# A change to a kernel

A Trainium2 kernel in Tile. Each change is traced through the code before it is run; then its result is given, and at the end why.

## The inputs

From the reference program:

~~~python
D_MODEL = 1024
BATCH = 1
SEQ = 512
DEPTH = 1
GRID_W = 64
CTX_LEN = 256
EPS = 1e-6
GLA_HEADS = 4
GLA_DK = D_MODEL // 2 // GLA_HEADS
GLA_DV = D_MODEL // GLA_HEADS
GLA_QK = GLA_HEADS * GLA_DK
GLA_V = GLA_HEADS * GLA_DV
GLA_RANK = 16
GLA_TAU = 16.0
GLA_CHUNK = 64
SSM_INNER = 2 * D_MODEL
SSM_HEADDIM = 64
SSM_HEADS = SSM_INNER // SSM_HEADDIM
SSM_GROUPS = 4
SSM_HPG = SSM_HEADS // SSM_GROUPS
SSM_STATE = 128
SSM_BC = SSM_GROUPS * SSM_STATE
SSM_CONV = 4
CONV_LEFT = 2
SSM_CONV_DIM = SSM_INNER + 2 * SSM_BC
SSM_CHUNK = 128
D_FF = ((8 * D_MODEL // 3 + 255) // 256) * 256
IN_WIDTHS = (GLA_QK, GLA_QK, GLA_V, GLA_V, GLA_RANK, GLA_RANK,
             SSM_INNER, SSM_INNER, SSM_BC, SSM_BC, SSM_HEADS, SSM_HEADS,
             D_MODEL, D_MODEL)
D_IN = sum(IN_WIDTHS)
_first_inputs = first_inputs
_narrow_inputs = first_inputs
DEPTH_2 = 2
HEAD_DIM = 64
A_GROUPS = 4
A_WIDTH = A_GROUPS * HEAD_DIM
A_CHUNK = 128
B_HEADS = 4
B_WIDTH = B_HEADS * HEAD_DIM
def setup_inputs(seed=0):
    out = dict(first_inputs(seed))
    for name, value in second_inputs(seed + 1).items():
        if name != "x":
            out[name + "_2"] = value
    return out
def setup_inputs(seed=0):
    import zlib
    import numpy as np
    out = dict(_drawn_inputs(seed))
    spreads = {}
    factors = {}
    for name, (base, spread) in spreads.items():
        noise = np.random.default_rng([zlib.crc32(name.encode()), seed]).standard_normal(out[name].shape)
        drawn = base * np.exp(spread * noise) if base else spread * noise
        out[name] = __import__('jax').numpy.asarray(drawn.astype(out[name].dtype))
    for name, factor in factors.items():
        out[name] = (out[name] * factor).astype(out[name].dtype)
    return out
~~~

## The kernel

This version passes the check below. Parts that the changes do not touch are left out, as marked.

~~~python
from contextlib import ExitStack, nullcontext
import numpy as np
import concourse.bass as bass
import concourse.tile as tile
from concourse import mybir
F32 = mybir.dt.float32
F32R = mybir.dt.float32r
BF = mybir.dt.bfloat16
I32 = mybir.dt.int32
AF = mybir.ActivationFunctionType
OP = mybir.AluOpType
PSUM = bass.MemoryType.PSUM
DRAM = bass.MemoryType.DRAM
P = 128
D = 1024
S = 512
CTX = 256
NK = D // P
FF = 2816
NF = FF // P
EPS = 1e-6
LN_EPS = 1e-5
ALPHA = 4.0 ** 0.25
_WIDTHS = [512, 512, 1024, 1024, 16, 16, 2048, 2048, 512, 512, 32, 32, 1024, 1024]
_NAMES = ["q", "k", "v", "r", "lrf", "lrb", "z", "xs", "bm", "cm", "dtf", "dtb", "ga", "gb"]
def _feat(w, nc=1):
    K, C = w.shape
    n = 128 * nc
    return np.ascontiguousarray(w.reshape(K // P, P, C // n, n).transpose(2, 1, 0, 3).reshape(C // n, P, K // P * n))
def _tok(w, kk, n):
    K, C = w.shape
    return np.ascontiguousarray(
        w.reshape(K // (P * kk), kk, P, C // n, n).transpose(3, 0, 2, 1, 4).reshape(C // n, K // (P * kk), P, kk * n))
def _col(v):
    return np.asarray(v).reshape(-1, P).T
def _pad(a, rows):
    a = np.asarray(a)
    return np.concatenate([a, np.zeros((rows - a.shape[0],) + a.shape[1:], a.dtype)], 0)
class _Pack:
    def __init__(self):
        self.at, self.parts, self.n = {}, [], 0
    def add(self, name, a):
        a = np.ascontiguousarray(a, dtype=np.float32)
        assert a.shape[0] == P and a.ndim == 2, (name, a.shape)
        self.at[name] = (self.n, a.shape[1])
        self.parts.append(a)
        self.n += a.shape[1]
def prep(x):
    A = {}
    g = {k: np.asarray(v) for k, v in x.items()}
    w_in = g["w_in"][0]
    off, at = 0, {}
    for n, w in zip(_NAMES, _WIDTHS):
        at[n] = (off, w)
        off += w
    def cols(n, a=0, b=None):
        o, w = at[n]
        return w_in[:, o + a:o + (w if b is None else b)]
# ... lines 59 to 175 left out
    def __init__(self, *t):
        self.t = t
    def __getitem__(self, i):
        return self.t[i // 2][:, (i % 2) * 256:(i % 2) * 256 + 256]
def build(tc, I, out, at, dbg=None, stop=None):
    nc = tc.nc
    V, SC, G, PE = nc.vector, nc.scalar, nc.gpsimd, nc.tensor
    M_, A_, S_ = OP.mult, OP.add, OP.subtract
    es = ExitStack()
    cp = es.enter_context(tc.tile_pool(name="cp", bufs=1))
    wp = es.enter_context(tc.tile_pool(name="wp", bufs=3))
    dp = es.enter_context(tc.tile_pool(name="dp", bufs=1, space=DRAM))
    cnt = [0]
    pools = []
    def nm(s):
        cnt[0] += 1
        return f"{s}_{cnt[0]}"
    class phase:
        def __init__(self, name):
            self.name = name
        def __enter__(self):
            self.es = ExitStack()
            pools.append(self.es.enter_context(tc.tile_pool(name=self.name, bufs=1)))
            return pools[-1]
        def __exit__(self, *a):
            pools.pop()
            return self.es.__exit__(*a)
    pending, last, recent = {}, {}, [None]
    nosync = mybir.DependencyInfo(mybir.DependencyClass.NoSync, mybir.DependencyReason.DATA)
    def new(pool, shape, dt, tag, bufs):
        t = pool.tile(shape, dt, tag=tag, bufs=bufs, name=nm(tag))
        pending[t.tensor.name] = (id(pool), tag)
        return t
    def note(o, ins):
        key = pending.pop(o.tensor.name, None)
        if key is not None:
            if key in last:
                tc.add_manual_dep(ins.ins, last[key].name, nosync, reason="slot order")
            last[key] = ins.ins
        recent[0] = ins.ins.name
        return ins
    def T(shape, tag, bufs=1, dt=F32, pool=None):
        return new(pool or pools[-1], shape, dt, tag, bufs)
    def W(tag, bufs=1, n=512, pool=None):
        return T([P, n], tag, bufs, F32, pool)
    banks = []
    class psum:
        def __init__(self, **tags):
            self.tags = tags
            assert sum(tags.values()) <= 8
        def __enter__(self):
            self.es = ExitStack()
            self.pool = self.es.enter_context(tc.tile_pool(name=nm("ps"), bufs=1, space=PSUM))
            banks.append(self)
        def __exit__(self, *a):
            banks.pop()
            return self.es.__exit__(*a)
    def PS(tag="sm"):
        return new(banks[-1].pool, [P, 512], F32, tag, banks[-1].tags[tag])
    def act(o, i, f, bias=0.0, scale=1.0, acc=None):
        ins = SC.activation(o, i, f, bias=bias, scale=scale, **({"accum_out": acc} if acc is not None else {}))
        note(o, ins)
        if acc is not None:
            note(acc, ins)
    def copy(o, i, scale=1.0):
        note(o, SC.activation(o, i, AF.Copy, scale=scale))
    def tt(o, a, b, op, e=V):
        note(o, e.tensor_tensor(o, a, b, op=op))
    def ts(o, a, s1, s2, op0, op1=None, e=V):
        if op1 is None:
            note(o, e.tensor_scalar(o, a, s1, None, op0=op0))
        else:
            note(o, e.tensor_scalar(o, a, s1, s2, op0=op0, op1=op1))
    def stt(o, a, s, b, op0, op1, e=V):
        note(o, e.scalar_tensor_tensor(o, a, s, b, op0=op0, op1=op1))
    def mm(o, l, r, st, sp):
        return note(o, PE.matmul(o, l, r, start=st, stop=sp))
    def load(o, i):
        return note(o, nc.sync.dma_start(o, i))
    def memset(o, v):
        return note(o, V.memset(o, v))
    def recip(o, i):
        note(o, V.reciprocal(o, i))
    def scan(o, d0, d1):
        note(o, V.tensor_tensor_scan(o, d0, d1, 0.0, op0=M_, op1=A_))
    C = cp.tile([P, I["cols"].shape[1]], F32, name="C")
    load(C, I["cols"])
    KC = cp.tile([P, I["consts"].shape[1]], F32, name="KC")
    def col(n, a=0, b=None):
        o, w = at[1][n]
        return C[:, o + a:o + (w if b is None else b)]
    def con(n):
        o, w = at[3][n]
        return KC[:, o:o + w]
    ones_b = cp.tile([P, 2], BF, name="ones_b")
    memset(ones_b, 1.0)
    mhalf = cp.tile([P, 1], F32, name="mhalf")
    memset(mhalf, -0.5)
    def rsq(a):
        tt(a, a, mhalf.to_broadcast(list(a.shape)), OP.pow, e=G)
    ident = con("ident")
    def tr(o, i):
        p = i.shape[0]
        note(o, PE.transpose(o, i, ident[:p, :p]))
    def wload(src, n=1024):
        raw = new(wp, [P, n], F32, "wr", 3)
        i = load(raw, src)
        if late[0]:
            tc.add_manual_dep(i.ins, late[0], nosync, reason="not before")
        return raw
    late = [None]
    spare = [False]
    def feed(src, n=1024, soon=True, gate=None, e=V):
        with tc.high_priority() if soon else nullcontext():
            raw = wload(src, n)
            if gate is not None:
                r2 = raw.rearrange("p (k c) -> p k c", k=2)
                tt(r2, r2, gate[:, None, :].to_broadcast([P, 2, 512]), M_, e=G)
            hi = new(wp, [P, n], F32R, "wh", 4)
            lo = new(wp, [P, n], F32R, "wl", 4)
            if spare[0]:
                ts(hi, raw, 1.0, None, M_)
                tt(lo, raw, hi.bitcast(F32), S_, e=G)
            else:
                copy(hi, raw)
                tt(lo, raw, hi.bitcast(F32), S_, e=e)
        return hi, lo
    def split(src, hl):
        copy(hl[0], src)
        tt(hl[1], src, hl[0].bitcast(F32), S_)
    PACE = (3, 3, 3, 3, 5, 4, 4, 1)
    pace = []
    def mm3(o, L, R, st, sp):
        first = mm(o, L[0], R[0], st, False)
        if pace:
            tc.add_manual_dep(first.ins, pace.pop(0), nosync, reason="pace")
        mm(o, L[0], R[1], False, False)
        mm(o, L[1], R[0], False, sp)
    def tap(n, a):
        if dbg is not None and n in dbg:
            load(dbg[n], a)
    def c4(a, nch=4):
        return a.rearrange("p (c t) -> p c t", c=nch)
# ... lines 319 to 331 left out
    def row_T(rows, k):
        p = PS()
        for t in range(len(rows)):
            tr(p[:, t * P:(t + 1) * P], rows[t][k // 4][:, (k % 4) * P:(k % 4) * P + P])
        return p
    qp = es.enter_context(tc.tile_pool(name="qp", bufs=1))
    def cond_col(src, bias, cc, k0, plus, tag, as_row):
        r = None if as_row else qp.tile([P, NK], F32, name=tag)
        d = dp.tile([1, D], F32, name=tag + "d") if as_row else None
        sums, accs = [], []
        prev = recent[0]
        def late(i):
            tc.add_manual_dep(i.ins, prev, nosync, reason="not before")
        for j in range(2):
            acc = W("cacc", NC[0])
            accs.append(acc)
            late(memset(acc, 0.0))
            load(acc[0:1], bias[:, k0 + 512 * j:k0 + 512 * j + 512])
# ... lines 350 to 355 left out
            for i in range(2):
                copy(s2[:, i], acc)
                tt(s3 if i else acc, acc, s2[:, i], S_, e=G)
            sums.append([s2[:, 0], s2[:, 1], s3])
        yield None
        for j in range(2):
            p = PS("dtr" if "dtr" in banks[-1].tags else "o2")
            if as_row:
                for i, a in enumerate(sums[j]):
                    mm(p[0:1], ones_b[:, 0:1], a, i == 0, i == 2)
                copy(accs[j][0:1], p[0:1])
                load(d[:, 512 * j:512 * j + 512], accs[j][0:1])
                continue
            for k in range(4):
                for i, a in enumerate(sums[j]):
                    mm(p[:, k:k + 1], a[:, k * P:(k + 1) * P], ones_b[:, 0:1], i == 0, i == 2)
            ts(r[:, 4 * j:4 * j + 4], p[:, :4], plus, None, A_)
        yield d.to_broadcast([P, D]) if as_row else r
    def silu_cols(src, tag):
        c1, th = qp.tile([P, NK], F32, name=tag), qp.tile([P, NK], F32, name=tag + "t")
        act(th, src, AF.Tanh, scale=0.5)
        stt(th, th, 1.0, src, A_, M_)
        ts(c1, th, 0.5, None, M_)
        return [c1[:, k:k + 1] for k in range(NK)]
    def to_row(c, scale, name):
        p = PS("dtr")
        tr(p[:NK, :P], c)
        t = W("ar")[:NK, :P]
        copy(t, p[:NK, :P], scale=scale)
        d = dp.tile([NK, P], F32, name=name + "d")
        load(d, t)
        return d.rearrange("k p -> (k p)")[None, :].to_broadcast([P, D])
    def row(d, tag, bufs=1):
        r = W(tag, bufs, 1024)
        load(r, d)
        return r
    Cl = [qp.tile([P, I["cols0"].shape[1]], F32, name=f"C{l}") for l in range(2)]
    def lcol(l, n, a=0, b=None):
        o, w = at[2][n]
        return Cl[l][:, o + a:o + (w if b is None else b)]
    def cond_loads(b):
        prev, ws = recent[0], []
        for hf in range(2):
            ws.append(W("wa", 2, 2048))
            tc.add_manual_dep(load(ws[hf], I["wa"][b, hf]).ins, prev, nosync, reason="not before")
        return ws
    def cond_block(r, b, ws):
        pr = PS("dtr")
        for hf, w in enumerate(ws):
            for kk in range(4):
                mm(pr[32 * kk:32 * kk + 32], cs[:, 4 * hf + kk], w[:, kk * 512:kk * 512 + 512], hf == 0, hf == 1)
        t = W("ar")
        copy(t, pr)
        p = PS("dtr")
        for i in range(4):
            tr(p[:, i * P:(i + 1) * P], t[:, i * P:(i + 1) * P])
        note(r, V.tensor_reduce(r, p.rearrange("p (i a j) -> p i j a", i=4, a=4)[:, :, 0], axis=mybir.AxisListType.X, op=A_))
        stt(r, r, 1.0 if b in (4, 5) else 0.0, col("ba_r", 4 * b, 4 * b + 4), A_, A_)
    def conditions():
        ws = cond_loads(0)
        for i, n in enumerate(("g1", "sh2", "sc2", "g2")):
            r = qp.tile([P, NK], F32, name=f"m{n}-1")
# ... lines 418 to 425 left out
        for l in range(2):
            for i, n in enumerate(("sh1", "sc1", "g1", "sh2", "sc2", "g2")):
                for r in cond_col(I[f"w2a{l}"], I[f"b2a{l}"], cc2, 1024 * i, 1.0 if n[:2] == "sc" else 0.0, f"m{n}{l}",
                                  n[0] == "g"):
                    if r is not None:
                        mod[l, n] = r
                    yield
    mod = {}
    parts = conditions()
    NC = [2, 4]
    def more(n):
        for _ in range(n):
            next(parts, None)
    hs = ExitStack()
    pe1 = ExitStack()
    ap = es.enter_context(tc.tile_pool(name="ap", bufs=1))
    pe1.enter_context(psum(acc=4, dtr=1, sm=3))
    hp = hs.enter_context(tc.tile_pool(name="hp", bufs=1))
    cs = hp.tile([P, NK, 32], F32, name="cs")
    hT = [[T([P, S], "act", 25, F32R, ap) for i in range(2)] for k in range(NK)]
    RT = 1
    hC = []
    for k in range(NK):
        t = T([P, S], "act", 25, F32R, ap)
        hC.append([t[:, :CTX], t[:, CTX:]])
    with phase("start"):
        memset(cs, 0.0)
# ... lines 453 to 462 left out
        def wa_load(b, hf):
            wa[b, hf] = W("wa", 3, 2048)
            late[0] = load(wa[b, hf], I["wa1"][b, hf]).ins.name
        wa_load(0, 0)
        wa_load(0, 1)
        for name, n in (("x", S), ("ctx", CTX)):
# ... lines 469 to 471 left out
            if name == "x":
                load(KC, I["consts"])
                first = [feed(s_, soon=False) for s_ in (I["w_lr"], I["w_qk"][0, 0], I["w_qk"][0, 1])]
        for name, n in (("x", S), ("ctx", CTX)):
            for t in range(0, n // P, RT):
# ... lines 477 to 482 left out
        for b in range(4):
# ... lines 484 to 498 left out
            def c2(a):
                return a[:, ks][:, :, None].to_broadcast([P, 2, 2])
# ... lines 501 to 518 left out
            for k in (2 * b, 2 * b + 1):
                for n, w in enumerate(first):
                    w = [a[:, k * P:(k + 1) * P] for a in w]
                    for i, j in ((0, 0), (0, 1), (1, 0)):
                        st, sp = k == 0 and i + j == 0, k == NK - 1 and i == 1
                        mm(pl[n], w[i], hT[k][j], st, sp)
                        if n != 1:
                            o = 128 * n
                            mm(pc[:, o:o + CTX], w[i], hC[k][j], st and n == 0, sp and n == 2)
        pc = (pc[:, :CTX], None, pc[:, CTX:])
        for l in range(2):
            load(Cl[l], I[f"cols{l}"])
    cc2 = silu_cols(lcol(0, "c"), "cc2")
    def ftile(src, ctx=False):
        w_ = feed(src)
        pl = PS("acc")
        pc = PS("acc") if ctx else None
        for k in range(NK):
            w = [a[:, k * P:(k + 1) * P] for a in w_]
            for i, j in ((0, 0), (0, 1), (1, 0)):
                st, sp = k == 0 and i + j == 0, k == NK - 1 and i == 1
                mm(pl, w[i], hT[k][j], st, sp)
                if ctx:
                    mm(pc[:, :CTX], w[i], hC[k][j], st, sp)
        return pl, pc
    def ttile(srcs, ctx=False):
        pl = [PS("acc"), PS("acc")]
        pc = PS("acc") if ctx else None
        for u in range(2):
            w_ = feed(srcs[u])
            for t in range(6 if ctx else 4):
                o = (pl[t // 2] if t < 4 else pc)[:, (t % 2) * 256:(t % 2) * 256 + 256]
                for kk in range(4):
# ... lines 552 to 554 left out
                    mm3(o, [a[:, tok:tok + P] for a in h], [a[:, kk * 256:(kk + 1) * 256] for a in w_],
                        k == 0 and t % 2 == 0, k == NK - 1 and t % 2 == 1)
        return pl, pc
    R = 64
    sp_oa = dp.tile([NK, P, S], F32, name="sp_oa")
    sp_ob = dp.tile([2 * NK, P, S], F32, name="sp_ob")
    sp_ga = dp.tile([NK, P, S], F32, name="sp_ga")
    sp_gb = dp.tile([NK, P, S], F32, name="sp_gb")
    sp_yb = dp.tile([NK, P, S], F32, name="sp_yb")
    NE, NL = 2, 1
    NH = 1
    NG = 7
    MS = (1, 2, 2, 2)
    GT0 = (0, 0, 0, 0)
    GT1 = (2, 2, 2, 0)
    def gate_tile(src, dst):
        pg, _ = ftile(src)
        t = W("evd", NE, pool=hp)
        act(t, pg, AF.Tanh, scale=0.5)
        load(dst, t)
    def load_T(src):
        r = []
        for k in range(NK):
            t = W("evl", NL, pool=hp)
            load(t, src[k])
            hl = [T([P, S], "act", 25, F32R, ap) for _ in range(2)]
            split(t, hl)
            r.append(hl)
        return r
    def gemm_T(src, rhs, tag="acc"):
        w_ = feed(src)
        p = PS(tag)
        for k in range(NK):
            mm3(p, [a[:, k * P:(k + 1) * P] for a in w_], rhs[k], k == 0, k == NK - 1)
        return p
    def spill(dst, p, tag="evs", bufs=1, scale=1.0):
        t = W(tag, bufs, pool=hp)
        copy(t, p, scale=scale)
        load(dst, t)
    def gla_B(h):
        a = T([P, 2 * (S + CTX)], "ga")
        parts = [(d, ctx, a[:, d * (S + CTX) + ctx * S:d * (S + CTX) + (S + CTX if ctx else S)])
                 for d in range(2) for ctx in (False, True)]
        m = []
        for d, ctx, v in parts:
# ... lines 600 to 603 left out
            act(v, p[:, :n], AF.Abs, bias=bias)
            m.append(T([P, n // P, 129], f"B{d}{int(ctx)}", 2))
            memset(m[-1][:, :, 0:1], 0.0)
            ts(m[-1][:, :, 1:129], c4(p[:, :n], n // P), bias, 0.0, A_, OP.min)
# ... lines 608 to 614 left out
        return m[0], m[2], m[1], m[3]
    def gla_dense(h, first=None):
        d = {}
        pq = first[0] if first else ftile(I["w_qk"][h, 0])[0]
        d["q"] = W("q", 2)
        copy(d["q"], pq, scale=float(P) ** -0.5)
        pk, pkc = first[1:] if first else ftile(I["w_qk"][h, 1], ctx=True)
        d["k"] = W("k", 2)
        copy(d["k"], pk)
# ... lines 624 to 630 left out
    def gla_gate(h, d):
        rp, _ = ttile(I["w_r"][h])
        d["g"] = _Rows(W("g0"), W("g1"))
        for i in range(2):
            t = d["g"].t[i]
            act(t, rp[i], AF.Tanh, scale=0.5)
            stt(t, t, 1.0, rp[i], A_, M_)
    def gla_scan(h, d):
# ... lines 639 to 647 left out
        def decayed(dirn, ctx):
            n, nch = (CTX, 2) if ctx else (S, 4)
            e = W("ex", 2)[:, :n]
            if dirn == 0:
                B = Cf if ctx else Bf
                tt(c4(e, nch), B[:, :, 128:129].to_broadcast([P, nch, P]), B[:, :, 1:129], S_)
                act(e, e, AF.Exp, scale=1 / 16)
            else:
                B = Cb if ctx else Bb
# ... lines 657 to 664 left out
        def state(kt, c, vv):
            p = PS()
            mm(p[:, :256], kt[:, c * P:(c + 1) * P], vv[c], True, True)
            return p[:, :256]
# ... lines 669 to 675 left out
        stt(Sb[3], u1, e128[:, 10:11], state(kt, 0, d["vc"]), M_, A_)
        kt = decayed(0, False)
        for c in range(3):
            stt(Sf[c + 1], Sf[c], e128[:, c:c + 1], state(kt, c, v), M_, A_)
        kt = decayed(1, False)
        for c in (3, 2, 1):
            stt(Sb[c - 1], Sb[c], e128[:, 4 + c:5 + c], state(kt, c, v), M_, A_)
# ... lines 683 to 690 left out
            def halves(a):
                return a.rearrange("p c (b w t) -> p c b w t", w=2, t=m)
# ... lines 693 to 720 left out
        on = _Rows(W("on0"), W("on1"))
        for hf in range(2):
            po = PS()
            for cc in range(2):
                c = 2 * hf + cc
                sl = slice(c * P, (c + 1) * P)
                o = po[:, cc * 256:(cc + 1) * 256]
                mm(o, att[:, sl], v[c], True, False)
                mm(o, qf[:, sl], Sf[c], False, False)
                mm(o, qb[:, sl], Sb[c], False, True)
            ss = T([P, 2], "ss", 2)
            for cc in range(2):
# ... lines 733 to 744 left out
    def ssd_steps():
# ... lines 746 to 749 left out
        for n, o, nch in ((S, 0, 4), (CTX, S, 2)):
# ... lines 751 to 782 left out
            if nch == 4:
# ... lines 784 to 789 left out
                for c2 in range(2):
                    pt = PS()
                    for cc in range(2):
                        for i, a_ in enumerate((X, d3, it, w)):
                            tr(pt[:, (cc * 4 + i) * R:(cc * 4 + i + 1) * R], a_[:, 2 * c2 + cc])
                    copy(TM[:, 2 * c2:2 * c2 + 2].rearrange("p a b c -> p (a b c)"), pt)
# ... lines 796 to 805 left out
    sp_A = dp.tile([R, 516], F32, name="sp_A")
    sp_e = dp.tile([R, 6], F32, name="sp_e")
    TM = hp.tile([P, 4, 4, R], F32, name="TM")
    TC = hp.tile([P, 2, R], F32, name="TC")
    EA = hp.tile([P, R, 6], F32, name="EA")
    dsk = hp.tile([P, 32], F32, name="dsk")
    cwh = hp.tile([P, 24, 4], F32, name="cwh")
    cbh = hp.tile([P, 24], F32, name="cbh")
    with phase("gla"):
# ... lines 815 to 835 left out
        load(rm, I["rm"])
        lv = {m: lvm[:, i] for i, m in enumerate((64, 32, 16, 8, 4, 2, 1))}
        ssd_steps()
        spare[0] = True
        B = gla_B(0)
        gates = iter([(I["w_ga"][j], sp_ga[j]) for j in range(NK)] + [(I["w_gb"][j], sp_gb[j]) for j in range(NG)])
        for h in range(4):
# ... lines 843 to 847 left out
            if h < 3:
                B = gla_B(h + 1)
# ... lines 850 to 852 left out
        for g_ in gates:
            gate_tile(*g_)
    spare[0] = False
    if stop == "gla":
        hs.close()
# ... lines 858 to 865 left out
    def hb(a, n=8):
        return a[:, :, None].to_broadcast([P, n, 64])
    def h8(a):
        return a.rearrange("p (h w) -> p h w", w=64)
# ... lines 870 to 882 left out
    def transposed(o, i, nch):
        pt = PS("dtr")
        for c in range(nch):
            tr(pt[:, c * P:(c + 1) * P], i[:, c * P:(c + 1) * P])
        copy(o, c4(pt[:, :nch * P], nch))
    def ssd_dense(g):
        d = {}
        U = I["w_bcx"][g]
# ... lines 891 to 925 left out
    def ssd_z(g, d):
        d["sz"] = T([P, 4, 512], "sz")
        for j in range(2):
            pl, _ = ttile(I["w_z"][2 * g + j])
            for b in range(2):
                th = W("th", 2)
                act(th, pl[b], AF.Tanh, scale=0.5)
                stt(d["sz"][:, 2 * b:2 * b + 2, j * 256:(j + 1) * 256], th.rearrange("p (t w) -> p t w", t=2), 1.0,
                    pl[b].rearrange("p (t w) -> p t w", t=2), A_, M_)
    def ssd_scan(g, d):
# ... lines 936 to 941 left out
        before = mL.bitcast(I32)[:, None, :].to_broadcast([P, 4, P])
        def step(c, rows, St, tag, bufs):
            w = W("w")
            tt(h8(w), h8(d["xh"][:, c]), hb(TM[:, c, 3, rows]), M_, e=G)
            p = PS()
            mm(p, d["bt"][:, c * P:(c + 1) * P], w, True, True)
            n = W(tag, bufs)
            tt(h8(n), h8(St), hb(EA[:, rows, c]), M_)
            tt(n, n, p, A_)
            return n
# ... lines 952 to 956 left out
        for c in range(4):
# ... lines 958 to 992 left out
                Sf = step(c, f8, Sf, "Sf", 2)
            ss = T([P, 1], "ss1", 2)
            sq = T([P, 512], "sq", 1, BF)
            act(sq, a1, AF.Square, acc=ss)
            ts(ss, ss, 1.0 / 512, 4 * EPS, M_, A_)
            rsq(ss)
            act(a1, a1, AF.Identity, scale=ss)
            ons.append(a1)
        for i in range(4):
            pt = PS()
            for c in range(4):
                tr(pt[:, c * P:(c + 1) * P], ons[c][:, i * P:(i + 1) * P])
            spill(sp_ob[4 * g + i], pt, scale=col("snw", 4 * g + i, 4 * g + i + 1))
    with phase("ssd"):
        mL = T([P, P], "mL")
        load(mL, I["mL"])
        for g in range(4):
            d = ssd_dense(g)
            if g == 0:
                for j in range(NG, NG + NH):
                    gate_tile(I["w_gb"][j], sp_gb[j])
            more(MS[g])
            ssd_z(g, d)
            ssd_scan(g, d)
        more(8 - sum(MS))
        for j in range(NG + NH, NK):
            gate_tile(I["w_gb"][j], sp_gb[j])
        oa = load_T(sp_oa)
        for j in range(NK):
            p = gemm_T(I["w_pa"][j], oa)
            t, u = W("evd", NE, pool=hp), W("evd", NE, pool=hp)
            load(t, sp_ga[j])
            stt(u, t, 1.0, p, A_, M_)
            load(sp_ga[j], u)
        ob = load_T(sp_ob[:NK])
        for j in range(NK):
            spill(sp_yb[j], gemm_T(I["w_pb"][0, j], ob), "evd", NE)
        ob = load_T(sp_ob[NK:])
    if stop == "ssd":
        hs.close()
        pe1.close()
        with phase("tap"):
            for i in range(16):
                t = W("t")
                load(t, sp_ob[i])
                tap(f"ob{i}", t)
        es.close()
        return
    hs.close()
    pe1.close()
    es.enter_context(psum(acc=2, sm=2, tp=1, o=1, ab=1, o2=1))
    bp = es.enter_context(tc.tile_pool(name="bp", bufs=1))
    pools.append(bp)
    B0, B1, B2 = ("tp", "o", "ab", "o2"), ("acc", "acc", "sm", "sm"), ("acc", "acc", "ab", "o2")
    def pair(tag="act"):
        return [T([P, S], tag, *((25, F32R, ap) if tag == "act" else (16, F32R, bp))) for _ in range(2)]
    def f32slot():
        return T([P, S], "act", 25, F32, ap)
    def aslot(dt):
        return T([P, S], "act", 25, dt, ap)
    def fslot(dt=F32):
        return T([P, S], "f", 8, dt)
    x = [[W("x", 8) for _ in range(2)] for _ in range(4)]
    K2 = T([P, I["consts2"].shape[1]], "K2")
    def con2(n):
        o, w = at[4][n]
        return K2[:, o:o + w]
    def tok(a, t):
        return [b[:, t * P:(t + 1) * P] for b in a]
    def gemm_R(src, lhs, use, tags, gate=None):
        nu = len(lhs) // 2
        for n in range(2):
            b = [PS(g) for g in tags[n]]
            for u in range(nu):
                w_ = feed(src[n, u], gate=None if gate is None else gate[:, n * 512:(n + 1) * 512])
                for t in range(4):
                    for kk in range(2):
                        mm3(b[t], lhs[2 * u + kk](t), [a[:, kk * 512:kk * 512 + 512] for a in w_],
                            u == 0 and kk == 0, u == nu - 1 and kk == 1)
            for t in range(4):
                use(t, n, b[t])
    def by_tok(pairs):
        return [lambda t, a=a: tok(a, t) for a in pairs]
    def add_gated(g, e=G):
        def use(t, n, p):
            u = W("gx", 2)
            tt(u, p, g[:, n * 512:(n + 1) * 512], M_)
            tt(x[t][n], x[t][n], u, A_, e=e)
        return use
    def add_scaled(g):
        def use(t, n, p):
            u = W("gx", 2)
            tt(u, p, g[:, n * 512:(n + 1) * 512], M_)
            stt(x[t][n], x[t][n], ALPHA, u, M_, A_)
        return use
    def plus(t, n, p):
        tt(x[t][n], x[t][n], p, A_)
    def plus_scaled(t, n, p):
        stt(x[t][n], x[t][n], ALPHA, p, M_, A_)
    def fold(g, b, sc, sh):
        s_ = T([P, NK], "fs")
        tt(s_, g, sc, M_)
        if b is None:
            return s_, sh
        t_ = T([P, NK], "ft")
        tt(t_, b, sc, M_)
        tt(t_, t_, sh, A_)
        return s_, t_
    def rms_rows(t, e=EPS):
        ss = T([P, 2], "ss2", 2)
        for j in range(2):
            sq = W("ro")
            act(sq, x[t][j], AF.Square, acc=ss[:, j:j + 1])
        rs = T([P, 1], "rs1", 2)
        tt(rs, ss[:, 0:1], ss[:, 1:2], A_)
        ts(rs, rs, 1.0 / D, e, M_, A_)
        rsq(rs)
        return rs
    def rms_first(t):
        rs = rms_rows(t)
        r = []
        for n in range(2):
            r.append(f32slot())
            ts(r[n], x[t][n], rs, None, M_)
        return r
    def rms_last(t):
        rs = rms_rows(t)
        for n in range(2):
            ts(x[t][n], x[t][n], rs, None, M_)
        return x[t]
    def ln_stats(t):
        st = T([P, 2, 6], "bst", 2)
        for n in range(2):
            note(st, V.bn_stats(st[:, n], x[t][n]))
        mv = T([P, 2], "bmv", 2)
        note(mv, V.bn_aggr(mv, st))
        rs = T([P, 1], "brs", 2)
        ts(rs, mv[:, 1:2], LN_EPS, None, A_)
        rsq(rs)
        return mv, rs
    def ln_rows(t):
        mv, rs = ln_stats(t)
        mr = T([P, 1], "bmr", 2)
        ts(mr, mv[:, 0:1], rs, -1.0, M_, M_)
        act(x[t][1], x[t][1], AF.Identity, bias=mr, scale=rs)
        ts(x[t][0], x[t][0], mv[:, 0:1], rs, S_, M_)
        return x[t]
    class Cat:
        def __init__(self, t):
            self.t = t
        def __getitem__(self, i):
            c = i[1]
            return self.t[c.start // 512][:, c.start % 512:c.start % 512 + c.stop - c.start]
    class First:
        def __init__(self, srcs, slot, n):
            self.srcs, self.slot, self.n = srcs, slot, n
        def load(self):
            self.w = []
            for i, s in enumerate(self.srcs):
                if i >= self.n:
                    self.w.append(feed(s, soon=False))
                    continue
                raw = wload(s)
                hl = [[self.slot(F32R) for _ in range(2)] for _ in range(2)]
                for j in range(2):
                    split(raw[:, j * 512:j * 512 + 512], [a[j] for a in hl])
                self.w.append([Cat(a) for a in hl])
        def half(self, hh, i):
            if i == 0:
                self.p = [PS(g) for g in ("acc", "acc", "sm")]
            for w_, p in zip(self.w, self.p):
                for k in range(NK):
                    o = slice(i * 256, i * 256 + 256)
                    mm3(p[:, o], [a[:, k * P:(k + 1) * P] for a in w_], [a[:, o] for a in hh[k]],
                        k == 0 and i == 0, k == NK - 1 and i == 1)
    def fold_tile(hh, rows, s_, t_, t, tags):
        o = slice(t * P, t * P + P)
        for i in range(2):
            p = PS(tags[i])
            for kk in range(4):
                tr(p[:, kk * P:(kk + 1) * P], rows[i][:, kk * P:(kk + 1) * P])
            u = W("gx", 2)
            for kk in range(4):
                k, c = 4 * i + kk, slice(kk * P, (kk + 1) * P)
                act(u[:, c], p[:, c], AF.Identity, bias=t_[:, k:k + 1], scale=s_[:, k:k + 1])
                split(u[:, c], [a[:, o] for a in hh[k]])
    def boundary(src, lhs, gate, norm, fs, tag, first, after=None):
        hh = [pair(tag) for _ in range(NK)] if fs else None
        if fs:
            fs = fs()
            first.load()
        nu = len(lhs(0)) // 2
        w_ = [[feed(src[n, u], gate=None if gate is None else gate[:, n * 512:(n + 1) * 512]) for u in range(nu)]
              for n in range(2)]
        tags = (("acc", "acc"), ("sm", "sm"), ("tp", "o"), ("ab", "o2"))
        for t in range(4):
            k_ = lhs(t // 2)
            for n in range(2):
                p = PS(tags[t][n])
                for u in range(nu):
                    for kk in range(2):
                        mm3(p, k_[2 * u + kk](t), [a[:, kk * 512:kk * 512 + 512] for a in w_[n][u]],
                            u == 0 and kk == 0, u == nu - 1 and kk == 1)
                plus(t, n, p)
            if t == 3 and fs:
                first.half(hh, 0)
            rows = norm(t)
            if fs:
                fold_tile(hh, rows, *fs, t, tags[t])
        if fs:
            first.half(hh, 1)
            if after:
                for t in range(4):
                    after(t)
        return hh
    def row_affine(gr, br):
        def use(t):
            for n in range(2):
                tt(x[t][n], x[t][n], gr[:, n * 512:(n + 1) * 512], M_)
                if br is not None:
                    tt(x[t][n], x[t][n], br[:, n * 512:(n + 1) * 512], A_)
        return use
    def bcast(src):
        r = W("row", 3, 1024)
        load(r, src)
        return r
    def ln_affine(l, which):
        return row_affine(bcast(I[f"{which}_g{l}"].to_broadcast([P, D])), bcast(I[f"{which}_b{l}"].to_broadcast([P, D])))
    def ffn(tile_, src, add0, add1, gate, cond, *rest, **kw):
        for i, (a, b) in enumerate(((0, 12), (12, 18), (18, 22))):
            gu = []
            for j in range(a, b):
                gu.append(tile_(j))
                if cond and j % 3 == 0 and j < 21:
                    more(2 if 0 < j < 18 else 1)
            if i < 2:
                gemm_R(src[:, a // 2:], by_tok(gu), add0 if i == 0 else add1, (B0, B1))
            else:
                return boundary(src[:, a // 2:], lambda i: by_tok(gu), gate, *rest, **kw)
    def dump(n=0):
        for t in range(4):
            for n in range(2):
                if dbg:
                    load(dbg["x1"][:, t, n * 512:(n + 1) * 512], x[t][n])
        es.close()
    mg = []
    for j in range(NK):
        p = gemm_T(I["w_pb"][1, j], ob, tag=("acc", "sm")[j % 2])
        ta, tb, ty = fslot(), fslot(), fslot()
        load(ta, sp_ga[j])
        load(tb, sp_gb[j])
        load(ty, sp_yb[j])
        tt(ty, ty, p, A_)
        stt(ty, tb, 1.0, ty, A_, M_)
        tt(ty, ty, ta, A_)
        mg.append(pair("act2"))
        split(ty, mg[-1])
    for t in range(4):
        for n in range(2):
            load(x[t][n], I["x"][t * P:(t + 1) * P, n * 512:(n + 1) * 512])
    g1 = bcast(mod[-1, "g1"])
    load(K2, I["consts2"])
    mg = by_tok(mg)
    gemm_R(I["w_out"], mg[:4], plus, (B0, B1), gate=g1)
    tt(mod[-1, "sc2"], mod[-1, "sc2"], col("n2w"), M_)
    first = First([I["w_g"][0], I["w_u"][0], I["w_g"][1]], fslot, 2)
    hh = boundary(I["w_out"][:, 2:], lambda i: mg[4:], g1, rms_first,
                  lambda: (mod[-1, "sc2"], mod[-1, "sh2"]), "act", first)
    def tiles(first, src_a, src_b, hh, j):
        r = []
        for i, s in enumerate((src_a[j], src_b[j])):
            r.append(first.p[2 * j + i] if 2 * j + i < 3 else gemm_T(s, hh, tag=("acc", "sm")[i]))
        return r
    def ffn1(j):
        pg, pu = tiles(first, I["w_g"], I["w_u"], hh, j)
        t = fslot()
        act(t, pg, AF.Tanh, scale=0.5)
        stt(t, t, 1.0, pg, A_, M_)
        tt(t, t, pu, M_)
        hl = pair("act" if 8 <= j < 12 or j >= 18 else "act2")
        split(t, hl)
        return hl
    g2 = bcast(mod[-1, "g2"])
    fnw = bcast(I["fnw"].to_broadcast([P, D]))
    def mixer_first(l):
        srcs = [I[f"w2c{l}"][i] for i in range(3)]
        return First(srcs, aslot, 3) if l else First(srcs, fslot, 2)
    nxt = mixer_first(0)
    hh = ffn(ffn1, I["w_dn"], add_gated(g2), add_gated(g2), g2, True, rms_last,
             lambda: fold(lcol(0, "fnw"), None, mod[0, "sc1"], mod[0, "sh1"]), "act2", nxt, row_affine(fnw, None))
    if stop == "b1":
        dump()
        return
    def g64(a):
        return a.rearrange("p (g w) -> p g w", w=64)
    def norm64(a, gg, bb):
        st = T([P, 16], "n64", 2)
        b8 = lambda x: x[:, :, None].to_broadcast([P, 8, 64])
        note(st, V.tensor_reduce(st[:, 0:8], g64(a), axis=mybir.AxisListType.X, op=A_))
        ts(st[:, 0:8], st[:, 0:8], 1.0 / 64, None, M_)
        tt(g64(a), g64(a), b8(st[:, 0:8]), S_)
        sq = W("ro")
        tt(sq, a, a, M_, e=G)
        V.tensor_reduce(st[:, 8:16], g64(sq), axis=mybir.AxisListType.X, op=A_)
        ts(st[:, 8:16], st[:, 8:16], 1.0 / 64, LN_EPS, M_, A_)
        rsq(st[:, 8:16])
        tt(g64(a), g64(a), b8(st[:, 8:16]), M_)
        a2 = a.rearrange("p (t w) -> p t w", t=2)
        tt(a2, a2, gg[:, None, :].to_broadcast([P, 2, 256]), M_)
        tt(a2, a2, bb[:, None, :].to_broadcast([P, 2, 256]), A_)
    def ttile2(srcs, hh):
        pl = [PS("acc"), PS("acc")]
        for u in range(2):
            w_ = feed(srcs[u])
            for kk in range(4):
                for t in (0, 2, 1, 3):
                    o = pl[t // 2][:, (t % 2) * 256:(t % 2) * 256 + 256]
                    k = 4 * u + kk
                    mm3(o, [a[:, t * P:(t + 1) * P] for a in hh[k]], [a[:, kk * 256:(kk + 1) * 256] for a in w_],
                        k == 0 and t % 2 == 0, k == NK - 1 and t % 2 == 1)
        return pl
    def layer(l, hh, first):
        w2 = {}
        for n in "kv":
            w2[n] = W("w2" + n, 1, P)
            load(w2[n], I[f"c2{n}{l}"])
        hid, kt = {}, {}
        for i, n in enumerate("kv"):
            kt[n] = f32slot()
            copy(kt[n], first.p[i])
        def compress(n):
            jb = W("row", 3, 1024).rearrange("p (j c) -> p j c", c=32)
            for hf in range(2):
                v = kt[n].rearrange("p (c j) -> p j c", j=16)[:, :, hf:hf + 31]
                ts(jb[:, 16 * hf:16 * hf + 16, 0:31], v, 1.0, None, M_)
            ts(jb[:, :, 31:32], lcol(l, "pos" + n)[:, :, None], 1.0, None, M_)
            ph = [PS("o"), PS("tp")]
            for q in range(2):
                w1 = wload(I[f"c1{n}{l}"][q])
                for j in range(16):
                    o = j % 4 * 32
                    for gi in range(2):
                        c = slice(gi * 64, gi * 64 + 64)
                        mm(ph[gi][o:o + 32, :64], jb[c, 16 * q + j], w1[c, j * 64:(j + 1) * 64], q == 0 and j < 4,
                           q == 1 and j >= 12)
                yield
            hr = W("cs", 1, 256)[:, :P]
            for gi in range(2):
                copy(hr[:, gi * 64:gi * 64 + 64], ph[gi][:, :64])
            ph = PS("o")
            tr(ph[:, :P], hr)
            hid[n] = T([P, 32], "hid" + n)
            note(hid[n], V.tensor_reduce(hid[n], ph[:, :P].rearrange("p (a c) -> p c a", a=4), axis=mybir.AxisListType.X, op=A_))
            hb_ = T([P, 1], "hb" + n)
            copy(hb_, hid[n][:, 31:32])
            act(hid[n], hid[n], AF.Gelu_apprx_tanh, bias=hb_)
            yield
        between = [s_ for n in "kv" for s_ in [compress(n)] * 3]
        half = [slice(0, 64), slice(64, 128)]
        qT, kT = [], []
        for i in range(6):
            p = gemm_T(I[f"w2c{l}"][2 + i], hh) if i else first.p[2]
            if i < 4:
                qT.append(f32slot())
                copy(qT[-1], p, scale=-0.125)
            else:
                kh = [T([P, S], "act", 25, F32R, ap) for _ in range(2)]
                kl = [T([P, S], "kl", 4, F32R) for _ in range(2)]
                for gi in range(2):
                    for o in (gi, 1 - gi):
                        copy(kh[gi][half[o]], p[half[gi]])
                    for o in (gi, 1 - gi):
                        tt(kl[gi][half[o]], p[half[gi]], kh[gi][half[gi]].bitcast(F32), S_)
                kT.append((kh, kl))
            next(between[i])
        p = PS("o")
        mm(p[:, :32], w2["k"], hid["k"], True, True)
        kcT = T([P, 64], "kcT")
        memset(kcT, 0.0)
        for gi in range(2):
            copy(kcT[half[gi], gi * 32:gi * 32 + 32], p[half[gi], :32], scale=-1.0)
        hr = W("cs", 1, 256)[:, :P]
        ts(hr.rearrange("p (r c) -> p r c", r=4), hid["v"][:, None, :].to_broadcast([P, 4, 32]), 1.0, None, M_)
        p = PS("o")
        mm(p[:, :P], hr, w2["v"], True, True)
        VB = T([P, 2, 4, 64], "VB")
        for gi in range(2):
            tt(VB[:, gi], p[:, None, gi * 64:gi * 64 + 64].to_broadcast([P, 4, 64]),
# ... lines 1381 to 1384 left out
        for u in range(4):
            w_ = feed(I[f"w2v{l}"][u], 560)
            for kk in range(2):
                for t in range(4):
                    k = 2 * u + kk
                    mm3(pl[t][:, :280], [a[:, t * P:(t + 1) * P] for a in hh[k]], [a[:, kk * 280:kk * 280 + 280] for a in w_],
                        k == 0, k == NK - 1)
        for t, p in enumerate(pl):
            act(gt[:, t], p[:, 256:280], AF.Tanh, scale=0.5)
            copy(vt[t], p[:, :256])
# ... lines 1395 to 1397 left out
        steps = []
        behind = None
        for t in range(4):
            y, behind = nsa(l, t, qT, kT, vt, gt, kcT, VB, steps, behind)
            yc.append(y)
        behind()
        for t in range(3):
            y = yc[t].pop()
            yc[t].extend(T([P, S], "act", 25, F32R, ap) for _ in range(2))
            copy(yc[t][0], y)
            tt(yc[t][1], y, yc[t][0].bitcast(F32), S_, e=G)
        pace.extend(s for i, s in enumerate(steps) for _ in range(PACE[i // 8]))
        *_, (ya, yb) = ab
        pace.clear()
        y2 = []
        for k in range(4):
            p = PS(("ab", "o2")[k % 2])
            for t in range(4):
                o = (t % 2) * 256 + (k % 2) * P
                tr(p[:, t * P:(t + 1) * P], (ya if k < 2 else yb)[t // 2][:, o:o + P])
            y2.append([fslot(F32R) for _ in range(2)])
            split(p, y2[-1])
        g1 = bcast(mod[l, "g1"])
        gemm_R(I[f"w2o{l}"], by_tok(y2), plus_scaled, (B2, B2), gate=g1)
        ycT = lambda i: [lambda t, k=k: tok(yc[t], k) for k in range(4)]
        up = I[f"w2u{l}"]
        first = First([up[0], up[NF], up[1]], aslot, 3)
        hh = boundary(I[f"w2o{l}"][:, 2:], ycT, g1, ln_rows,
                      lambda: fold(lcol(l, "ln1_g"), lcol(l, "ln1_b"), mod[l, "sc2"], mod[l, "sh2"]), "act2", first,
                      ln_affine(l, "ln1"))
        if stop == f"xl{l}":
            return None
        g2 = bcast(mod[l, "g2"])
        args = lambda j: ffn2(l, first, hh, j), I[f"w2d{l}"], add_scaled(g2), add_gated(g2), g2
        if l == 0:
            nxt = mixer_first(1)
# ... lines 1434 to 1437 left out
        def last_rows(t):
            mv, rs = ln_stats(t)
            for n in range(2):
                c = slice(n * 512, (n + 1) * 512)
                stt(x[t][n], x[t][n], mv[:, 0:1], rg[:, c], S_, M_)
                stt(x[t][n], x[t][n], rs, rb[:, c], M_, A_)
                load(out[t * P:(t + 1) * P, c], x[t][n])
        ffn(*args, False, last_rows, None, None, None)
    def nsa(l, t, qT, kT, vt, gt, kcT, VB, steps, behind):
        half = [slice(0, 64), slice(64, 128)]
        sl = slice(t * P, (t + 1) * P)
# ... lines 1449 to 1460 left out
        def weights(br, r0):
            es_ = {}
            for r in (r0, r0 + 1):
                for gi in range(2):
                    h = 4 * gi + r
                    p = PS()
                    kh, kl = kT[br]
                    s = mm(p[:, :n], qs[:, h], kh[gi][:, :n], True, False)
                    mm(p[:, :n], qs[:, h], kl[gi][:, :n], False, True)
                    steps.append(s.ins.name)
                    mx = T([P, 1], "smx", 3)
                    m = V.tensor_tensor_reduce(p[:, :n], p[:, :n], con2("NU")[:, S - n:], 1.0, 3e38, A_, OP.min, mx)
# ... lines 1473 to 1487 left out
        def values(br, r0, es_):
            for c in range(t + 1):
                p2 = PS(("tp", "sm")[c % 2])
                for gi in range(2):
                    for r in range(2):
                        tr(p2[:, (2 * gi + r) * P:(2 * gi + r + 1) * P], es_[gi, r0 + r][:, c * P:(c + 1) * P])
                eT = f32slot()
                copy(eT, p2)
                for gi in range(2):
                    o = br * P + 64 * gi
                    mm(po[half[gi], r0 * P:r0 * P + 256], vt[c][:, o:o + 64], eT[:, gi * 256:gi * 256 + 256], False,
                       br == 1 and r0 == 2 and c == t)
        def compressed():
            s3 = W("cs", 1, 256)
# ... lines 1502 to 1524 left out
            for r in range(4):
                for gi in range(2):
                    mm(po[half[gi], r * P:(r + 1) * P], VB[:, gi, r], pT[:, gi * P:(gi + 1) * P], r == 0, False)
        y = []
        w_ = weights(0, 0)
        if behind:
            behind()
        po = PS("o")
        compressed()
        for br, r0 in ((0, 2), (1, 0), (1, 2)):
            v_, w_ = w_, weights(br, r0)
            values(*v_)
        def rest():
            values(*w_)
            if t < 3:
                y.append(f32slot())
                copy(y[0], po)
            else:
                y.extend(T([P, S], "act", 25, F32R, ap) for _ in range(2))
                split(po, y)
        return y, rest
    def mixer_ab(l, hh):
        lnr = {}
        def lnrow(n):
            lnr[n] = W("lnr" + n[-1], 1, 256)
            load(lnr[n], I[f"{n}{l}"].to_broadcast([P, 256]))
# ... lines 1551 to 1556 left out
        ya, yb = [W("cw", 4) for _ in range(2)], [W("cw", 4) for _ in range(2)]
        for b, p in enumerate(ttile2(wab[0], hh)):
            ug = W("cacc", 2)
            act(ug, p, AF.Gelu_apprx_tanh)
# ... lines 1561 to 1565 left out
            tt(v4(ya[b]), v4(q), lcol(l, "bs")[:, None, :, None].to_broadcast([P, 2, 4, 64]), A_)
        for b, p in enumerate(ttile2(wab[1], hh)):
            ug = W("cacc", 2)
            act(ug, p, AF.Gelu_apprx_tanh)
# ... lines 1570 to 1574 left out
        def turned(p, b):
            t1, t2, ro = W("gx", 2), W("gx", 2), W("ro")
            for o, n in ((t1, "COS"), (t2, "SIN")):
                k = con2(n)[:, b * 64:b * 64 + 64].rearrange("p (t i) -> p t i", t=2)
                v3 = lambda a: a.rearrange("p (t h i) -> p t h i", t=2, i=32)
                tt(v3(o), v3(p), k[:, :, None, :].to_broadcast([P, 2, 8, 32]), M_)
            v1, v2, vo = [a.rearrange("p (h s i) -> p h s i", s=2, i=32) for a in (t1, t2, ro)]
            tt(vo[:, :, 0], v1[:, :, 0], v2[:, :, 1], S_)
            tt(vo[:, :, 1], v2[:, :, 0], v1[:, :, 1], A_)
            return ro
        def pairs(o, ro, scale):
            q = PS("ab")
            for i in range(4):
                tr(q[:, i * P:(i + 1) * P], ro[:, i * P:(i + 1) * P])
            copy(o, q, scale=scale)
        kT, kz, qT = [_Rows(fslot(), fslot()) for _ in range(3)]
        for b, p in enumerate(ttile2(wab[2], hh)):
            ro = turned(p, b)
            pairs(kT.t[b], ro, 0.125)
            v4 = lambda a: a.rearrange("p (t g w) -> p t g w", t=2, g=4)
            tt(v4(kz.t[b]), v4(ro), con2("ZE")[:, None, :, None].to_broadcast([P, 2, 4, 64]), M_)
        yield
        for b, p in enumerate(ttile2(wab[3], hh)):
            pairs(qT.t[b], turned(p, b), 1.0)
        yield
        state = None
        for b, p in enumerate(ttile2(wab[4], hh)):
            v = fslot()
            copy(v, p)
            po = PS("o2")
            for t in (2 * b, 2 * b + 1):
# ... lines 1606 to 1620 left out
                for i in range(2):
                    if t:
                        mm(po[:, o0 + i * P:o0 + (i + 1) * P], qx[:, i * P:(i + 1) * P], state[:, i],
                           t % 2 == 0 and i == 0, False)
                    for h in (2 * i, 2 * i + 1):
                        hs_ = slice(h * 64, h * 64 + 64)
                        mm(po[:, o0 + h * 64:o0 + h * 64 + 64], sc[:, h * P:(h + 1) * P], vv[:, hs_],
                           t == 0 and h == 0, t % 2 == 1 and h == 3)
                if t < 3:
                    pk = PS("ab")
# ... lines 1631 to 1640 left out
            norm64(yb[b], lnr["b_gn_g"], lnr["b_gn_b"])
        for b, p in enumerate(ttile2(wab[5], hh)):
            gs = W("cacc", 2)
            act(gs, p, AF.Tanh, scale=0.5)
            stt(gs, gs, 1.0, p, A_, M_)
            tt(yb[b], yb[b], gs, M_)
        yield ya, yb
    def ffn2(l, first, hh, j):
        r = []
        for i, (jj, p) in enumerate(zip((j, NF + j), tiles(first, I[f"w2u{l}"], I[f"w2u{l}"][NF:], hh, j))):
            a = fslot()
            cw = cwl[l][:, 3 * jj:3 * jj + 3]
            act(a, p, AF.Identity, bias=cbl[l][:, jj:jj + 1], scale=cw[:, 2:3])
            stt(a[:, 1:], p[:, :S - 1], cw[:, 1:2], a[:, 1:], M_, A_)
            stt(a[:, 2:], p[:, :S - 2], cw[:, 0:1], a[:, 2:], M_, A_)
            r.append(a)
        th = fslot()
        act(th, r[0], AF.Tanh)
# ... lines 1659 to 1664 left out
    for l in range(2):
        w, b = lcol(l, "cw"), lcol(l, "cb")
        ts(w[:, :3 * NF], w[:, :3 * NF], 0.5, None, M_)
        ts(b[:, :NF], b[:, :NF], 0.5, None, M_)
        cwl.append(w)
        cbl.append(b)
    for l in range(2):
        r = layer(l, hh, nxt)
# ... lines 1673 to 1679 left out
def kernel(**inputs):
    import concourse.bacc as _bacc
    from concourse.bass_utils import run_bass_kernel_spmd as _run
    arrays, at = prep(inputs)
    nc = _bacc.Bacc("TRN2", target_bir_lowering=False, num_devices=1, dynamic_dma_scratch_size=1024)
    feeds, I = {}, {}
    for name, a in arrays.items():
        feeds[f"in_{name}_dram"] = a
        I[name] = nc.dram_tensor(f"in_{name}_dram", a.shape, mybir.dt.from_np(a.dtype), kind="ExternalInput").ap()
    out = nc.dram_tensor("out_0_dram", (S, D), F32, kind="ExternalOutput").ap()
# ... lines 1690 to 1694 left out
~~~

## The check

Each version is built for the chip and then run in the instruction-level simulator with its race detector on. The run must end, and the outputs must be finite and agree with the reference within bounds. A version can fail by a data race, a semaphore race, a deadlock, NaN or inf, wrong values, a read of memory that it has not written, or a refusal by the build. The simulator fills memory that was never written with NaN and refuses most reads of bytes that still belong to an earlier tile. Tile gives a tile its slot at its first write; tiles of one tag take their slots in the order in which the code first writes them, while other ready work may be reordered; a deadlock over slots is found when the kernel is built. The race detector takes semaphore waits and drains, with what follows from them, as order. Queue order serves between TensorE's matmuls and transposes, except in the row-tile case below; on another engine it does not order a compute instruction's write after an earlier compute instruction's read, whatever the distance. It also counts as data races, when nothing orders them, two engines on one PSUM bank and 32-partition quadrant, reads included; two matmuls from different row tiles of one tiling mode into one bank and quadrant; and two Pool instructions in which different Q7 cores both read or both write the same 16 partitions, the cores being counted from each operand's start partition. A wait on an engine's compute instruction covers its earlier compute instructions. Most reads of SBUF or PSUM bytes last written under another tensor's name are refused, padding included.

## Change 1, to the kernel above

~~~diff
--- before.py
+++ after.py
@@ -1145,7 +1145,7 @@
             return self.t[c.start // 512][:, c.start % 512:c.start % 512 + c.stop - c.start]
     class First:
         def __init__(self, srcs, slot, n):
-            self.srcs, self.slot, self.n = srcs, slot, n
+            self.srcs, self.slot, self.n, self.w = srcs, slot, n, None
         def load(self):
             self.w = []
             for i, s in enumerate(self.srcs):
@@ -1180,21 +1180,27 @@
         hh = [pair(tag) for _ in range(NK)] if fs else None
         if fs:
             fs = fs()
-            first.load()
+            if first.n < 3 or not first.w:
+                first.load()
         nu = len(lhs(0)) // 2
         w_ = [[feed(src[n, u], gate=None if gate is None else gate[:, n * 512:(n + 1) * 512]) for u in range(nu)]
               for n in range(2)]
         tags = (("acc", "acc"), ("sm", "sm"), ("tp", "o"), ("ab", "o2"))
+        behind = None
         for t in range(4):
             k_ = lhs(t // 2)
             for n in range(2):
                 p = PS(tags[t][n])
+                if behind:
+                    pace.append(behind)
                 for u in range(nu):
                     for kk in range(2):
                         mm3(p, k_[2 * u + kk](t), [a[:, kk * 512:kk * 512 + 512] for a in w_[n][u]],
                             u == 0 and kk == 0, u == nu - 1 and kk == 1)
+                behind = recent[0]
                 plus(t, n, p)
             if t == 3 and fs:
+                pace.append(behind)
                 first.half(hh, 0)
             rows = norm(t)
             if fs:
@@ -1222,6 +1228,8 @@
         for i, (a, b) in enumerate(((0, 12), (12, 18), (18, 22))):
             gu = []
             for j in range(a, b):
+                if j == 20 and rest[3] and rest[3].n == 3:
+                    rest[3].load()
                 gu.append(tile_(j))
                 if cond and j % 3 == 0 and j < 21:
                     more(2 if 0 < j < 18 else 1)
~~~

### Trace

1. Diff, in order.
 - `First.__init__` adds `self.w = None`; host state only.
 - `boundary` skips `first.load()` if `first.n` is 3 and `first.w` is set; this concerns tags "wr" and "act".
 - `boundary` gains `behind`, the name in `recent[0]` after each block's matmuls. It is appended to `pace` before the next block and before `first.half(hh, 0)`, adding NoSync edges between PE matmuls.
 - `ffn` calls `rest[3].load()` at `j == 20` when that object has n of 3; tags "wr" (3) and "act" (25).

2. Does the early load hit a None or a wrong object? The last call passes `last_rows, None, None, None`, so `rest[3]` is None and the test short-circuits. `ffn1` passes `nxt` with n of 2, so nothing happens. Layer 0 can pass `mixer_first(1)` with n of 3, but that call's lines are left out. The layer's own `first` goes straight to `boundary` with `w` None and is loaded there. No fault here.

3. Does the early load run out of "act" slots? It takes 3 × 4 = 12. Which tag `ffn2` gives its pairs is left out. If they are all "act", tiles 18 and 19 hold 4 and 20 and 21 another 4; 8 + 12 = 20 of 25. The second group's 12 are read by a `gemm_R` written earlier, so their release does not wait on the load. The "wr" slots are consumed by the load's own splits. On the printed lines this closes.

4. Which edges does `pace` make? `mm` calls `note`, which sets `recent[0]`, so after the loops `behind` is the block's last matmul; it is taken before `plus`. The next block's first `mm3` pops it. For (t,n): (0,1) follows (0,0), (1,0) follows (0,1), and so on to (3,1); `half(hh, 0)` then follows (3,1). One append meets one pop, so `pace` stays empty between uses. By themselves these edges all point forward.

5. Do the weights of one boundary fit their slots under that order? Take the first boundary: `boundary(I["w_out"][:, 2:], lambda i: mg[4:], ...)`. `mg[4:]` has 4 entries, so nu = 2 and `w_` makes 2 × 2 = 4 feeds: w00, w01, w10, w11. Before them `first.load()` runs with `fslot` and n of 2: i = 0 and 1 go to "f" slots, and i = 2 goes to `feed(s, soon=False)`; call it F. Each feed writes `new(wp, [P, n], F32R, "wh", 4)` and "wl" with 4. First-write order is F, w00, w01, w10, w11: five tiles in four slots.

6. How did the code before the change live with five in four? w00 and w01 are read only by the n = 0 blocks. Those use banks "acc", "sm", "tp" and "ab", each the first of its tag in this boundary, so PE could run (0,0), (1,0), (2,0), (3,0) ahead of (0,1). That released w00, and w11 took its slot. No edge forbade it.

7. Does the chain still allow it? (0,1) with u = 1 reads `w_[1][1]`, which is w11. Its "wh" slot must come from one of:
 - F, last read in `first.half(hh, 1)`, after `fold_tile` of t = 3;
 - w00 or w01, last read in (3,0);
 - w10, last read in (3,1).
 Block (1,0) now waits on the last matmul of (0,1), and (3,0) follows it through the chain. `half(hh, 1)` needs `hh` columns made from `x[3]`, whose `plus` needs (3,0) and (3,1). Every release therefore lies behind (0,1), and (0,1) lies behind a release.

8. Could earlier weight tiles supply another slot? All earlier "wh" tiles may be free, but the total is still four, all taken by F, w00, w01 and w10. First writes keep code order through `note`'s "slot order" edge, so w11 cannot displace F. The cycle stands on every schedule.

9. Forecast: operands and memory rules are untouched, and the early load shows no fault on the printed lines. The certain fault is the slot cycle on "wh"/"wl" in the first boundary, met when the build schedules it, before any run.

Verdict before the run: it deadlocks (chance of passing: 4 in 100).

### Result

The version deadlocked.

~~~text
DeadlockException: Deadlock detected!
Tile kcT_3654_20257 (needed by I-20258, InstMemset from kernel.py::256) is waiting for a slot of tag 'kcT' of pool 'bp' (bufs=1); all of that tag's slots are held by kcT_2415_13564.
Tile lnrg_2794_15122 (needed by I-15123, InstDMACopy from kernel.py::254) is waiting for a slot of tag 'lnrg' of pool 'bp' (bufs=1); all of that tag's slots are held by lnrg_2761_14845.
Tile lnrb_2795_15125 (needed by I-15126, InstDMACopy from kernel.py::254) is waiting for a slot of tag 'lnrb' of pool 'bp' (bufs=1); all of that tag's slots are held by lnrb_2762_14847.
Tile w2k_3599_19892 (needed by I-19893, InstDMACopy from kernel.py::254) is waiting for a slot of tag 'w2k' of pool 'bp' (bufs=1); all of that tag's slots are held by w2k_2360_13199.
Tile w2v_3600_19894 (needed by I-19895, InstDMACopy from kernel.py::254) is waiting for a slot of tag 'w2v' of pool 'bp' (bufs=1); all of that tag's slots are held by w2v_2361_13201.
Tile cng_2523_13998 (needed by I-13999, InstTensorScalarPtr from kernel.py::248) is waiting for a slot of tag 'cng' of pool 'bp' (bufs=1); all of that tag's slots are held by cng_2456_13772.
Tile wr_1851_10144 (needed by I-10145, InstDMACopy from kernel.py::254) is waiting for a slot of tag 'wr' of pool 'wp' (bufs=3); all of that tag's slots are held by wr_1759_9517, wr_1840_10074, wr_1847_10113.
Tile wh_1760_9520 (needed by I-9522, InstActivation from kernel.py::241) is waiting for a slot of tag 'wh' of pool 'wp' (bufs=4); all of that tag's slots are held by wh_1748_9492, wh_1751_9499, wh_1754_9506, wh_1757_9513.
If the tiles on a line above must be live at the same time, raise bufs= for their tag or give some of them another tag.
  line 1698, in kernel: with tile.TileContext(nc, schedule_with_timeline_sim=True) as tc:
~~~

## Trying a fix

Steps 5 to 8 found this. wh_1760 is w11; its line's four holders, wh_1748, wh_1751, wh_1754 and wh_1757, are F, w00, w01 and w10. The chain's `if behind:` sets it off, and the `mixer_first(0)` boundary, also n of 2, repeats it.

~~~diff
--- before.py
+++ after.py
@@ -1192,5 +1192,5 @@
             for n in range(2):
                 p = PS(tags[t][n])
-                if behind:
+                if behind and (not fs or first.n == 3):
                     pace.append(behind)
                 for u in range(nu):
~~~

With n of 2 the blocks are free again, so (3,0) can precede (0,1) and release w00 for w11. Elsewhere `first.load()` makes no feed, so four weights fill four slots and the chain stays. The edge before `half(hh, 0)` points forward from (3,1), which needs nothing from it. The remaining risk is the early load: 20 of 25 "act" slots if `ffn2` uses that tag, a count that rests on left-out lines. Chance of passing: 82 in 100.

The patched version passed the check.

The pass confirms that, without the chain where n is 2, five weight tiles pass through four slots; no chip ran it. The patch cures the fault for the check and gives up the block order in two boundaries, after the first `w_out` product and at the end of the `ffn` call that uses `ffn1`. The `half(hh, 0)` edge and the early load passed along with it, neither tested alone; the forecast's 20 of 25 rests partly on left-out lines.

## Why change 1 failed

Tile orders first writes of one tag as the code writes them, and a slot comes free only after its tile's last use. An ordering edge that puts every such last use behind the block waiting for the slot therefore closes a cycle. Before the change no printed edge put an n = 0 block behind an n = 1 block (the slot order of "acc" and "sm" only starts (0,1) after (0,0) and (1,1) after (1,0)), so the n = 0 blocks, each with a bank of its own, could finish ahead of the first n = 1 block.

On a chip. The build stops while the instructions are being ordered, so no program exists and nothing reaches a chip.

The trace in hindsight. Step 7 decided it, with `(0,1) with u = 1 reads w_[1][1]`; steps 5 and 8 supply the count and hold.

Steps 2 and 3 rested partly on left-out lines: the layer 0 call and the tag that `ffn2` uses. The patched version keeps the load at `j == 20` and passed, so that doubt closes for the check. Step 6's account of the earlier schedule is an inference from the printed edges; no run shows that order. The trace stopped at the first boundary; the one that ends the `ffn` call with `ffn1` also has five weight tiles for four slots.

To carry over. When an added ordering edge fixes the order of matmul blocks, count the weight tiles that must be live at once against their tag's `bufs`, including a tile fed earlier and read only after the blocks, and check whether every release now lies behind the block that needs the next slot.
